# A change to a kernel

A Trainium2 kernel in Tile. Each change is traced through the code before it is run; then its result is given, and at the end why.

## The inputs

From the reference program:

~~~python
D_MODEL = 1024
BATCH = 1
SEQ = 256
DEPTH = 2
CHUNK = 64
Q_BLOCK = 128
N_GROUPS = 4
GROUP_WIDTH = D_MODEL // N_GROUPS
D_MIX = N_GROUPS * GROUP_WIDTH
HEAD_DIM = 64
N_HEADS_G = GROUP_WIDTH // HEAD_DIM
DIFF_D = HEAD_DIM // 2
Q_LORA = 256
KV_LORA = 128
QK_NOPE = 64
QK_ROPE = 32
V_HEAD = HEAD_DIM
ROPE_THETA = 10000.0
IDX_HEADS = 8
IDX_DIM = 32
TOPK_MAX = 256
BAND_CHUNKS = 8
REL_CLIP = 128
D_FF = 2816
N_EXPERTS = 8
TOP_K = 2
D_FF_EXPERT = 3584
N_DENSE = (DEPTH + 1) // 2
N_MOE = DEPTH // 2
EPS = 1e-6
IN_LAYOUT = (
    ('a_q', N_HEADS_G * 2 * DIFF_D), ('a_k', N_HEADS_G * 2 * DIFF_D), ('a_v', N_HEADS_G * 2 * DIFF_D),
    ('b_qd', Q_LORA), ('b_kvd', KV_LORA), ('b_kr', QK_ROPE),
    ('c_q', GROUP_WIDTH), ('c_k', GROUP_WIDTH), ('c_v', GROUP_WIDTH),
    ('c_qi', IDX_HEADS * IDX_DIM), ('c_ki', IDX_DIM), ('c_wi', IDX_HEADS),
    ('d_q', GROUP_WIDTH), ('d_k', GROUP_WIDTH), ('d_v', GROUP_WIDTH),
)
DEPTH_2 = 1
N_HEADS_NA = 8
GRID_W = 64
def setup_inputs(seed=0):
    out = dict(first_inputs(seed))
    for name, value in second_inputs(seed + 1).items():
        if name != "x":
            out[name + "_2"] = value
    return out
def setup_inputs(seed=0):
    import zlib
    import numpy as np
    out = dict(_drawn_inputs(seed))
    spreads = {}
    factors = {'mla_q_norm_g': 8.0, 'band_rel_bias': 2.978, 'ffn2_post_g_2': 3.524}
    for name, (base, spread) in spreads.items():
        noise = np.random.default_rng([zlib.crc32(name.encode()), seed]).standard_normal(out[name].shape)
        drawn = base * np.exp(spread * noise) if base else spread * noise
        out[name] = jnp.asarray(drawn.astype(out[name].dtype))
    for name, factor in factors.items():
        out[name] = (out[name] * factor).astype(out[name].dtype)
    return out
~~~

## The kernel

This version passes the check below. Parts that the changes do not touch are left out, as marked.

~~~python
import math
from contextlib import ExitStack
import concourse.bass as bass
import concourse.tile as tile
from concourse import mybir
from concourse._compat import with_exitstack
F32 = mybir.dt.float32
F32R = mybir.dt.float32r
BF16 = mybir.dt.bfloat16
I32 = mybir.dt.int32
AF = mybir.ActivationFunctionType
ALU = mybir.AluOpType
AX = mybir.AxisListType
D = 1024
T = 128
NEG = -1e30
EPS = 1e-6
D_IN = 3016
D_FF = 2816
FFE = 3584
NE = 8
ADA = 6 * D
W_IN_BLOCKS = ((1696, 2208), (2208, 2504), (1184, 1696), (768, 1184), (0, 512), (512, 768), (2504, 3016))
FF_BLOCKS = ((0, 256),) + tuple((a, a + 512) for a in range(256, D_FF, 512))
FFE_BLOCKS = tuple((a, a + 512) for a in range(0, FFE, 512))
QKV_BLOCKS = tuple((i * 512, i * 512 + 512) for i in range(6))
HALVES = ((0, 512), (512, 1024))
CST_ATT = 4 * 128 + 4 * 256 + 128 + 256
CST_LC = 512
STAGES = 4
MOE_EXTRA = 4
FFN_EXTRA = 4
CST_GEN = 128 * 5 + 128
def up_granules(blocks):
    return [(kg * 4, 4, c0, c1) for c0, c1 in blocks for kg in range(2)]
def down_granules(blocks):
    return [(c0 // 128, (c1 - c0) // 128, n0, n1) for c0, c1 in blocks for n0, n1 in HALVES]
def out_granules():
    return [(kg * 4, 4, n0, n1) for kg in range(2) for n0, n1 in HALVES]
PLANS = {
# ... lines 41 to 49 left out
OFFS = {}
# ... lines 51 to 56 left out
COLS = {}
# ... lines 58 to 63 left out
NCOLS = _n
ROW_GM0, ROW_GF0, ROW_GM1, ROW_GF1, ROW_FIN, ROW_P1, ROW_PM, ROW_P2, ROW_OG = range(9)
@with_exitstack
def kernel_body(ctx: ExitStack, tc: tile.TileContext, a: dict, out: bass.AP):
    nc = tc.nc
    PS = bass.MemoryType.PSUM
    per = ctx.enter_context(tc.tile_pool(name="per", bufs=1))
    stp = ctx.enter_context(tc.tile_pool(name="stp", bufs=STAGES))
    spl = ctx.enter_context(tc.tile_pool(name="spl", bufs=4))
    wk = ctx.enter_context(tc.tile_pool(name="wk", bufs=2))
    psum = ctx.enter_context(tc.tile_pool(name="psum", bufs=4, space=PS))
    def hps(name="hps"):
        return psum.tile([T, 512], F32, tag="h", name=name, bufs=2)
    def pps(name="pps"):
        return psum.tile([T, 512], F32, tag="pj", name=name, bufs=2)
    def aps(name="aps"):
        return psum.tile([T, 512], F32, tag="acc", name=name)
    def small(shape, dt=F32, name="sm", bufs=2):
        return wk.tile(shape, dt, tag=f"{name}{shape[1]}", name=name, bufs=bufs)
    cols = per.tile([T, NCOLS], F32, name="cols")
    nc.scalar.dma_start(cols, a["cols"])
    gen = per.tile([T, CST_GEN], F32, name="gen")
    nc.scalar.dma_start(gen, a["cst_gen"])
    x = [per.tile([T, D], F32, name=f"x{t}") for t in range(2)]
# ... lines 88 to 95 left out
    def col(name):
        s, e = COLS[name]
        return cols[:, s:e]
    extra = {"pool": None, "n": 0, "free": 0}
    def wload(key, flat, i, base=0, pool=None, tag="st"):
        k0, nk, c0, c1 = PLANS[key][i]
        w = c1 - c0
        o = base + OFFS[key][0][i]
        if pool is None:
            pool = stp
            if extra["pool"] is not None:
                extra["n"] += 1
                if extra["n"] > STAGES and extra["n"] % 2:
                    pool, tag = extra["pool"], "sx"
        st = pool.tile([T, 2048], F32, tag=tag, name=tag)
        nc.sync.dma_start(st[:, :nk * w], flat[o:o + T * nk * w].rearrange("(p f) -> p f", p=T))
        return st, nk, w
    def stages(pool):
        extra["pool"] = pool
        extra["n"] = 0
    def wsplit(ld, pool=None, pre=""):
        st, nk, w = ld
        res = []
        for k in range(0, nk, 2):
            n = min(2, nk - k)
            hi = (pool or spl).tile([T, 1024], F32R, tag=pre + "hi", name="hi")
            lo = (pool or spl).tile([T, 1024], F32R, tag=pre + "lo", name="lo")
            src = st[:, k * w:(k + n) * w]
            nc.scalar.copy(hi[:, :n * w], src)
            nc.vector.tensor_tensor(lo[:, :n * w], src, hi[:, :n * w].bitcast(F32), op=ALU.subtract)
            for j in range(n):
                res.append((hi[:, j * w:(j + 1) * w], lo[:, j * w:(j + 1) * w]))
        return res
    def mm3(ps, xh, xl, wh, wl, start, stop):
        nc.tensor.matmul(ps, xh, wh, start=start, stop=False)
        nc.tensor.matmul(ps, xh, wl, start=False, stop=False)
        nc.tensor.matmul(ps, xl, wh, start=False, stop=stop)
    def split_to(hi, lo, src):
        nc.scalar.copy(hi, src)
        nc.vector.tensor_tensor(lo, src, hi.bitcast(F32), op=ALU.subtract)
    def rsqrt(v, y, u, z, r, scale):
        nc.vector.tensor_scalar(y.bitcast(I32), v.bitcast(I32), -0.5, float(0x5F3759DF), op0=ALU.mult, op1=ALU.add)
        def residue():
            if v.shape[-1] == 1:
                nc.vector.scalar_tensor_tensor(u, y, y, v, op0=ALU.mult, op1=ALU.mult)
            else:
                nc.vector.tensor_tensor(u, y, y, op=ALU.mult)
                nc.vector.tensor_tensor(u, u, v, op=ALU.mult)
# ... lines 144 to 150 left out
    def sum_tile(k):
        return small([T, 8], name=f"rs{k}")
    def rstd(s, parts, n, scale=1.0):
        v, y, u, z, r = (s[:, i:i + 1] for i in range(2, 7))
        if parts == 2:
            nc.vector.scalar_tensor_tensor(v, s[:, 0:1], n * EPS, s[:, 1:2], op0=ALU.add, op1=ALU.add)
        else:
            nc.vector.tensor_scalar(v, s[:, 0:1], n * EPS, None, op0=ALU.add)
        rsqrt(v, y, u, z, r, scale * math.sqrt(n))
        return r
    def rms(parts, n, k, scale=1.0):
        s = sum_tile(k)
        for i, p in enumerate(parts):
            j = wk.tile([T, p.shape[-1]], BF16, tag="junk", name="junk", bufs=2, padded_shape=[T, 512])
            nc.scalar.activation(j, p, AF.Square, accum_out=s[:, i:i + 1])
        return rstd(s, len(parts), n, scale)
    def halves(v):
        return [v[:, 0:512], v[:, 512:1024]]
    def norm_y(t):
        r = rms(halves(x[t]), D, f"x{t}")
        y = wk.tile([T, D], F32, tag="y", name="y", bufs=2)
        for h in range(2):
            nc.vector.tensor_scalar(halves(y)[h], halves(x[t])[h], r, None, op0=ALU.mult)
        return y
    def hT_tiles():
        return [(wk.tile([T, 8, T], F32R, tag="hT", name="hTh", bufs=4),
                 wk.tile([T, 8, T], F32R, tag="hT", name="hTl", bufs=4)) for _ in range(2)]
    def norm_tr(t, y):
        ps = []
        for c in range(0, 8, 4):
            p = hps("trn")
            for j in range(4):
                nc.tensor.transpose(p[:, j * T:(j + 1) * T], y[:, (c + j) * T:(c + j + 1) * T], ident)
            ps.append(p)
        return ps
    def norm_ev(t, y, ps, hT, gain, shift=None):
        for c, p in zip((0, 4), ps):
            full = y[:, c * T:(c + 4) * T].rearrange("p (a b) -> p a b", a=4)
            for j in range(4):
                src, dst, g = p[:, j * T:(j + 1) * T], full[:, j, :], gain[:, c + j:c + j + 1]
                b = None if shift is None else shift[:, c + j:c + j + 1]
                if j % 2:
                    if b is None:
                        nc.scalar.activation(dst, src, AF.Copy, scale=g)
                    else:
                        nc.scalar.activation(dst, src, AF.Identity, scale=g, bias=b)
                elif b is None:
                    nc.vector.tensor_scalar(dst, src, g, None, op0=ALU.mult)
                else:
                    nc.vector.tensor_scalar(dst, src, g, b, op0=ALU.mult, op1=ALU.add)
            split_to(hT[t][0][:, c:c + 4, :], hT[t][1][:, c:c + 4, :], full)
    def scaled_hT(t, hT, gain):
        for h in range(2):
            p = hps("trx")
            for j in range(4):
                nc.tensor.transpose(p[:, j * T:(j + 1) * T], halves(x[t])[h][:, j * T:(j + 1) * T], ident)
            for j in range(4):
                c, src = 4 * h + j, p[:, j * T:(j + 1) * T]
                g = gain[:, c:c + 1]
                nc.scalar.activation(hT[t][0][:, c, :], src, AF.Copy, scale=g)
                nc.vector.scalar_tensor_tensor(hT[t][1][:, c, :], src, g, hT[t][0][:, c, :].bitcast(F32),
                                               op0=ALU.mult, op1=ALU.subtract)
    def row_rstd(t, k):
        return rms(halves(x[t]), D, f"{k}{t}")
    def norm_hT(t, hT, gain, shift=None):
        y = norm_y(t)
        norm_ev(t, y, norm_tr(t, y), hT, gain, shift)
    s_col = per.tile([T, 8], F32, name="s_col")
    nc.scalar.activation(s_col, col("c"), AF.Silu)
    s_rep = wk.tile([T, 8, T], F32, tag="hT", name="s_rep", bufs=4)
    nc.vector.tensor_copy(s_rep, s_col.unsqueeze(2).to_broadcast([T, 8, T]))
    mods = {}
    def ada(l, sec, on_pe=()):
        base = l * OFFS["ada"][1]
        if on_pe:
            acc = wk.tile([T, D], F32, tag="hT", name="adacc", bufs=4)
        else:
            acc = wk.tile([T, D], F32, tag="y", name="adacc", bufs=2)
        p = [aps(f"adp{h}") for h in range(2)] if on_pe else None
        first = True
# ... lines 231 to 252 left out
        m = per.tile([T, 8], F32, name=f"mod{l}_{sec}")
        mods[l, sec] = m
        if on_pe:
            for h in range(2):
                nc.tensor.matmul(p[h], ones, halves(acc)[h], start=False, stop=True)
            for h in range(2):
                jk = wk.tile([T, 512], BF16, tag="junk", name="adj", bufs=2)
# ... lines 260 to 275 left out
    def load_row(r):
        row = wk.tile([T, D], F32, tag="row", name="row", bufs=2)
        nc.scalar.dma_start(row, a["rows"][r:r + 1, :].to_broadcast([T, D]))
        return row
    def project(hT, key, flat, bi, base=0):
        p = [pps(f"pj{t}") for t in range(2)]
        for kg in range(2):
            ld = wload(key, flat, 2 * bi + kg, base=base)
            w = ld[2]
            ws = wsplit(ld)
            for t in range(2):
                for k in range(4):
                    kk = kg * 4 + k
                    mm3(p[t][:, :w], hT[t][0][:, kk, :], hT[t][1][:, kk, :], *ws[k], kk == 0, kk == 7)
        return [q[:, :w] for q in p]
# ... lines 291 to 293 left out
        def step(kg, t):
            if kg not in ws:
                ws[kg] = [wsplit(wload("w_out", flat, kg * 2 + n, base=base)) for n in range(2)]
            if acc[t] is None:
                acc[t] = [aps(f"o{t}{n}") for n in range(2)]
            for n in range(2):
                for k in range(4):
                    kk = kg * 4 + k
                    mm3(acc[t][n], oT[t][0][:, kk, :], oT[t][1][:, kk, :], *ws[kg][n][k], kk == 0, kk == 7)
            if kg == 1:
                post(t, acc[t])
        return step
    def gated_residual(row):
        def post(t, acc):
            for n in range(2):
                xs = halves(x[t])[n]
                nc.vector.tensor_tensor(acc[n], acc[n], halves(row)[n], op=ALU.mult)
                nc.vector.tensor_tensor(xs, acc[n], xs, op=ALU.add)
        return post
    def normed_residual(row, scale=1.0):
        def post(t, acc):
            r = rms(acc, D, f"p{t}", scale)
            for n in range(2):
                xs = halves(x[t])[n]
                nc.vector.scalar_tensor_tensor(acc[n], acc[n], r, halves(row)[n], op0=ALU.mult, op1=ALU.mult)
                nc.vector.tensor_tensor(xs, acc[n], xs, op=ALU.add)
        return post
    def dense_ffn(hT, w1, w3, w2, post, hook=None, r=None):
        with ExitStack() as es:
            fp = es.enter_context(tc.tile_pool(name="ffp", bufs=2, reuse_waits="tile"))
            stages(es.enter_context(tc.tile_pool(name="ffx", bufs=FFN_EXTRA, reuse_waits="tile")))
# ... lines 325 to 327 left out
            def transposes(b, g, t):
                nw = (FF_BLOCKS[b][1] - FF_BLOCKS[b][0]) // T
                p = hps("gtr")
                for j in range(nw):
                    nc.tensor.transpose(p[:, j * T:(j + 1) * T], g[t][:, j * T:(j + 1) * T], ident)
                gh = fp.tile([T, 512], F32R, tag=f"gh{t}", name="gh")
                gl = fp.tile([T, 512], F32R, tag=f"gl{t}", name="gl")
                split_to(gh[:, :nw * T], gl[:, :nw * T], p[:, :nw * T])
                return gh, gl
            prev = None
            for b in range(nb + 1):
                gT = [None, None]
                if b < nb:
                    w = FF_BLOCKS[b][1] - FF_BLOCKS[b][0]
                    hs = []
                    for wi, flat in enumerate((w1, w3)):
# ... lines 344 to 353 left out
                        if wi == 0:
                            for t in range(2):
                                s = fp.tile([T, 512], F32, tag="s", name="s", bufs=3)
                                nc.scalar.activation(s[:, :w], p[t][:, :w], AF.Silu, scale=r[t] if r else 1.0)
                                hs.append(s)
                        else:
                            g = []
                            for t in range(2):
                                gg = fp.tile([T, 512], F32, tag="g", name="g", bufs=4)
# ... lines 363 to 390 left out
    def softmax(t, nk, hs, logits, bias, lg):
        nh = len(hs)
        nm = small([T, nh], name="nm", bufs=3)
        sm = small([T, nh], name="sme", bufs=3)
        rc = small([T, nh], name="rc", bufs=3)
        for i, h in enumerate(hs):
            nc.vector.tensor_tensor_reduce(lg[:, i, :nk], logits(h), bias(h), op0=ALU.add, op1=ALU.min,
                                           scale=-1.0, scalar=3e38, accum_out=nm[:, i:i + 1])
            nc.scalar.activation(lg[:, i, :nk], lg[:, i, :nk], AF.Exp, bias=nm[:, i:i + 1], scale=-1.0,
                                 accum_out=sm[:, i:i + 1])
        nc.vector.reciprocal(rc, sm)
        return rc, sm
    ev = [0]
    def evac(dst, src, act=2):
        ev[0] += 1
        if ev[0] % act:
            nc.scalar.copy(dst, src)
        else:
            nc.vector.tensor_copy(dst, src)
    def transpose_p(ap, pt, lg, idx, nk):
        nkc = nk // T
        per_bank = 4 // nkc
        for i0 in range(0, len(idx), per_bank):
            sub = idx[i0:i0 + per_bank]
            p = hps("ptr")
            for j, i in enumerate(sub):
                for kc in range(nkc):
                    s = (j * nkc + kc) * T
                    nc.tensor.transpose(p[:, s:s + T], lg[:, i, kc * T:(kc + 1) * T], ident)
            evac(pt[:, i0:i0 + len(sub), :nkc, :],
                 p[:, :len(sub) * nk].rearrange("p (a b c) -> p a b c", a=len(sub), b=nkc))
    def pv(po, pt, heads, v, nk):
        nkc = nk // T
        for i, h in enumerate(heads):
            for kc in range(nkc):
                nc.tensor.matmul(po[:, i, :], pt[:, i, kc, :], v(h, kc), start=kc == 0, stop=kc == nkc - 1)
    def per_head(v, n):
        return v.unsqueeze(2).to_broadcast([T, v.shape[-1], n])
    def put_oT(oT, t, ch, o, gcol=None):
        n = o.shape[-1] // T
        p = hps("otr")
        for c in range(n):
            nc.tensor.transpose(p[:, c * T:(c + 1) * T], o[:, c * T:(c + 1) * T], ident)
        src = p[:, :n * T].rearrange("p (c q) -> p c q", c=n)
        if gcol is not None:
            f = o.rearrange("p (c q) -> p c q", c=n)
            nc.scalar.activation(f, src, AF.Copy, scale=gcol)
            src = f
        split_to(oT[t][0][:, ch:ch + n, :], oT[t][1][:, ch:ch + n, :], src)
    def mix1(l, hT, hook, post):
        base = l * OFFS["w_in"][1]
        with tc.tile_pool(name="ap", bufs=1, reuse_waits="tile") as ap:
            att = ap.tile([T, CST_ATT], F32, tag="att", name="att")
            nc.scalar.dma_start(att, a["cst_att"])
            oT = [(ap.tile([T, 8, T], F32R, name=f"oTh{t}"), ap.tile([T, 8, T], F32R, name=f"oTl{t}"))
                  for t in range(2)]
            NK = (128, 256)
            def alibi(t, h):
                return att[:, h * 128:(h + 1) * 128] if t == 0 else att[:, 512 + h * 256:512 + (h + 1) * 256]
            def mask(t):
                return att[:, 1536:1664] if t == 0 else att[:, 1664:1920]
            def dba(t, h):
                return dbias[:, h * 128:(h + 1) * 128] if t == 0 else dbias[:, 512 + h * 256:512 + (h + 1) * 256]
            def nat(bi, w, tag="nat", pad=512):
                p = project(hT, "w_in", a["w_in"], bi, base=base)
                r = []
                for t in range(2):
                    n = ap.tile([T, w], F32, tag=tag, name=f"nat{bi}{t}", bufs=4 if tag == "nat" else 2,
                                padded_shape=[T, pad])
                    nc.scalar.copy(n, p[t])
                    r.append(n)
                hook(bi)
                return r
            def qT_from(srcs, scale, name):
                q = ap.tile([T, 2, 256], F32, tag="qT", name=name, bufs=2)
                for t in range(2):
                    p = hps("qtr")
                    for c in range(2):
                        nc.tensor.transpose(p[:, c * T:(c + 1) * T], srcs[t][:, c * T:(c + 1) * T], ident)
                    nc.scalar.activation(q[:, :, t * T:(t + 1) * T],
                                         p[:, :256].rearrange("p (c q) -> p c q", c=2), AF.Copy, scale=scale)
                return q
            def kbd_from(srcs, name):
                kb = ap.tile([T, 2, 2, 256], F32, tag="kbd", name=name, bufs=4)
                nc.gpsimd.memset(kb, 0.0)
                for t in range(2):
                    p = hps("ktr")
                    for c in range(2):
                        nc.tensor.transpose(p[:, c * T:(c + 1) * T], srcs[t][:, c * T:(c + 1) * T], ident)
                    pc = p[:, :256].rearrange("p (c q) -> p c q", c=2)
                    for g in range(2):
                        evac(kb[g * 64:(g + 1) * 64, :, g, t * T:(t + 1) * T], pc[g * 64:(g + 1) * 64])
                return kb
            def kbd4_from(srcs, name):
                kb = ap.tile([T, 4, 256], F32, tag="kbd", name=name, bufs=4)
                nc.gpsimd.memset(kb, 0.0)
                p = hps("ktr4")
                for t in range(2):
                    nc.tensor.transpose(p[:, t * T:(t + 1) * T], srcs[t], ident)
                for g in range(4):
                    evac(kb[g * 32:(g + 1) * 32, g, :], p[g * 32:(g + 1) * 32, :256])
                return kb
            def pair_logits(t, qT, kb):
                nk = NK[t]
                cache = {}
                def f(h):
                    hp, i = divmod(h, 2)
                    if hp not in cache:
                        p = aps("lgp")
                        nc.tensor.matmul(p[:, :2 * nk].rearrange("p (a b) -> p a b", a=2),
                                         qT[:, hp, t * T:(t + 1) * T], kb[:, hp, :, :nk], start=True, stop=True)
                        cache[hp] = p
                    return cache[hp][:, i * nk:(i + 1) * nk]
                return f
            def lgt(n=4):
                return ap.tile([T, n, 256], F32, tag="lg", name="lg", bufs=2)
            def ptt():
                return ap.tile([T, 2, 2, T], F32, tag="pT", name="pT", bufs=3)
            def onat():
                return ap.tile([T, 256], F32, tag="k1", name="onat", bufs=4)
            def finish(t, ch, lg, rc, v):
                nk = NK[t]
                po = aps("po")[:, :256].rearrange("p (h e) -> p h e", h=4)
                for i in (0, 2):
                    pt = ptt()
                    transpose_p(ap, pt, lg, [i, i + 1], nk)
                    pv(po[:, i:i + 2, :], pt, [i, i + 1], v, nk)
                o = onat()
                nc.vector.tensor_tensor(o.rearrange("p (h e) -> p h e", h=4), po, per_head(rc, 64), op=ALU.mult)
                put_oT(oT, t, ch, o)
            pend = [None]
            def unit(S, P):
                S()
                if pend[0] is not None:
                    pend[0]()
                pend[0] = P
            def flush():
                pend[0]()
                pend[0] = None
            def head_unit(t, ch, logits, bias, v, pre=None):
                nk = NK[t]
                st = {}
                def S():
                    lg = lgt()
                    if pre is not None:
                        pre(lg)
                    st["lg"] = lg
                    st["rc"], _ = softmax(t, nk, range(4), logits(), bias(lg), lg)
                def P():
                    finish(t, ch, st["lg"], st["rc"], v)
                return S, P
            a1 = nat(4, 512)
            a2 = nat(5, 256, "natv", 256)
            lamv = ap.tile([T, 160], F32, tag="k1", name="lamv", bufs=4, padded_shape=[T, 256])
# ... lines 545 to 562 left out
            def a_unit(t, c):
# ... lines 564 to 568 left out
                    def alog(i):
                        k = i // per_b
                        if k not in cache:
                            p = aps("alg")
                            nc.tensor.matmul(p.rearrange("p (a b) -> p a b", a=per_b), qTa[:, c, t * T:(t + 1) * T],
                                             kba[c][:, k * per_b:(k + 1) * per_b, :nk], start=True, stop=True)
                            cache[k] = p
                        i = i % per_b
                        return cache[k][:, i * nk:(i + 1) * nk]
# ... lines 578 to 580 left out
                def P():
# ... lines 582 to 595 left out
                    pv(po[:, 2 * c:2 * c + 2, :], pt, range(2),
                       lambda i, kc: a2[kc][:, (c * 2 + i) * 64:(c * 2 + i + 1) * 64], nk)
                    if c == 0:
                        return
# ... lines 600 to 604 left out
                    for h in range(4):
                        j = wk.tile([T, 64], BF16, tag="junk", name="junk", bufs=2, padded_shape=[T, 512])
# ... lines 607 to 620 left out
            for t in range(2):
                krep = ap.tile([T, 4, 32], F32, tag="k1", name="krep", bufs=4, padded_shape=[T, 8, 32])
# ... lines 623 to 626 left out
            for t in range(2):
# ... lines 628 to 630 left out
                sc = ap.tile([T, 256], F32, tag="k1", name="sc", bufs=4)
                first = True
                for c in range(2):
                    nh = 512 // nk
                    for g0 in range(0, 4, nh):
# ... lines 636 to 638 left out
                        rl = ap.tile([T, 512], F32, tag="rl", name="rl", bufs=2)
                        nc.scalar.activation(rl, p, AF.Relu)
                        for g in range(nh):
                            h = c * 4 + g0 + g
                            nc.vector.scalar_tensor_tensor(sc[:, :nk], rl[:, g * nk:(g + 1) * nk], wi[:, h:h + 1],
                                                           mask(t) if first else sc[:, :nk],
                                                           op0=ALU.mult, op1=ALU.add)
                            first = False
                for _ in range(8):
                    m8 = small([T, 8], name="m8")
# ... lines 649 to 653 left out
            ust = stp.tile([T, 2048], F32, tag="st", name="ust")
# ... lines 655 to 658 left out
            qTb = ap.tile([96, 4, 256], F32, tag="kbd", name="qTb", bufs=4)
            kTb = ap.tile([96, 4, 256], F32, tag="kbd", name="kTb", bufs=4)
            vb = []
            def bc(v, n):
                return v.unsqueeze(1).to_broadcast([T, n, v.shape[-1]])
            for t in range(2):
                rp = rope[:, t * 64:(t + 1) * 64]
                cosd, sind = rp[:, 0:32], rp[:, 32:64]
                qy = ap.tile([T, 384], F32, tag="bq", name="qy", bufs=4)
# ... lines 668 to 674 left out
                qyT = ap.tile([T, 384], F32, tag="bq", name="qyT", bufs=4)
                gq = col(f"qn{l}")
                for c in range(3):
                    g = gq[:, c:c + 1] if c < 2 else col(f"kvn{l}")
                    nc.scalar.activation(qyT[:, c * T:(c + 1) * T], p[:, c * T:(c + 1) * T], AF.Copy, scale=g)
                pq = hps("uqp")
# ... lines 681 to 684 left out
                qn = ap.tile([T, 4, 96], F32, tag="bq", name="qn", bufs=4)
                kn = ap.tile([T, 4, 96], F32, tag="bq", name="kn", bufs=4)
                vt = ap.tile([T, 4, 64], F32, tag="vb", name="vb", bufs=2)
# ... lines 688 to 692 left out
                r1 = ap.tile([T, 4, 32], F32, tag="r1", name="r1", bufs=1)
                r2 = ap.tile([T, 4, 32], F32, tag="r2", name="r2", bufs=1)
# ... lines 695 to 709 left out
                def make():
                    nk = NK[t]
                    cache = {}
                    def blog(h):
                        hp, i = divmod(h, 2)
                        if hp not in cache:
                            cache[hp] = aps("blg")
                        sl = cache[hp][:, i * nk:(i + 1) * nk]
                        nc.tensor.matmul(sl, qTb[:, h, t * T:(t + 1) * T], kTb[:, h, :nk], start=True, stop=True)
                        return sl
                    return blog
                return make
            for t in range(2):
                unit(*head_unit(t, 2, b_logits(t), lambda lg, t=t: (lambda h: mask(t)),
                                lambda h, kc: vb[kc][:, h, :]))
            c1 = nat(2, 512)
            qTc = qT_from([c[:, 0:256] for c in c1], 0.125, "qTc")
            kbc = kbd_from([c[:, 256:512] for c in c1], "kbc")
            def c_unit(t):
                nk = NK[t]
                def pre(lg):
                    for h in range(4):
                        nc.vector.tensor_tensor(lg[:, h, :nk], alibi(t, h), sels[t][:, :nk], op=ALU.add)
                return head_unit(t, 4, lambda: pair_logits(t, qTc, kbc), lambda lg: (lambda h: lg[:, h, :nk]),
                                 lambda h, kc: c2[kc][:, h * 64:(h + 1) * 64], pre)
            unit(*c_unit(0))
            d1 = nat(6, 512)
            qTd = qT_from([c[:, 40:296] for c in c3], 0.125, "qTd")
            kbd = kbd_from([c[:, 0:256] for c in d1], "kbdd")
            dbias = stp.tile([T, 2048], F32, tag="st", name="dbias")
            nc.sync.dma_start(dbias[:, 0:4 * 384], a["dbias"][l])
            def d_unit(t):
                return head_unit(t, 6, lambda: pair_logits(t, qTd, kbd), lambda lg: (lambda h: dba(t, h)),
                                 lambda h, kc: d1[kc][:, 256 + h * 64:256 + (h + 1) * 64])
            step = out_proj(oT, a["w_out"], l * OFFS["w_out"][1], post)
            unit(*d_unit(0))
# ... lines 746 to 752 left out
    def moe_gather(mp, rnd, e, posm, yh, yl, gain, shift):
        oh = []
        ps = [hps("gat") for _ in range(2)]
        for t in range(2):
            o = mp.tile([T, T], F32R, tag=f"oh{t}", name="oh")
            pcol = posm[t][:, e:e + 1]
            if rnd:
                pc2 = small([T, 1], name="pc2")
                nc.vector.tensor_scalar(pc2, pcol, float(-T), None, op0=ALU.add)
                pcol = pc2
            nc.vector.tensor_scalar(o, iota, pcol, None, op0=ALU.is_equal)
            oh.append(o)
            for n in range(2):
                for i, src in enumerate((yh[t], yl[t])):
                    nc.tensor.matmul(ps[n], o, src[:, n * 512:(n + 1) * 512], start=t + i == 0, stop=t + i == 2)
        xg = mp.tile([T, D], F32, tag="xg", name="xg", bufs=1)
        for n in range(2):
            nc.scalar.copy(halves(xg)[n], ps[n])
        xh = wk.tile([T, 8, T], F32R, tag="hT", name="xeh", bufs=4)
        xl = wk.tile([T, 8, T], F32R, tag="hT", name="xel", bufs=4)
        for c in range(0, 8, 4):
            p = hps("xtr")
            for j in range(4):
                nc.tensor.transpose(p[:, j * T:(j + 1) * T], xg[:, (c + j) * T:(c + j + 1) * T], ident)
            full = xg[:, c * T:(c + 4) * T].rearrange("p (a b) -> p a b", a=4)
            for j in range(4):
                nc.vector.tensor_scalar(full[:, j, :], p[:, j * T:(j + 1) * T], gain[:, c + j:c + j + 1],
                                        shift[:, c + j:c + j + 1], op0=ALU.mult, op1=ALU.add)
            split_to(xh[:, c:c + 4, :], xl[:, c:c + 4, :], full)
        p = hps("ohT")
        for t in range(2):
            nc.tensor.transpose(p[:, t * T:(t + 1) * T], oh[t].bitcast(F32), ident)
        ohT = mp.tile([T, 256], F32R, tag="ohT", name="ohT")
        nc.scalar.copy(ohT, p[:, :256])
        return xh, xl, ohT
    def moe_pass(mp, rnd, gate, posm, yh, yl, accs, grow, gain, shift, ld_fn, split_fn):
        nb = len(FFE_BLOCKS)
        def gather(e):
            return moe_gather(mp, rnd, e, posm, yh, yl, gain, shift)
        def scatter(e, acc, ohT):
            for n in range(2):
                sl = slice(n * 512, n * 512 + 512)
                eh = mp.tile([T, 512], F32R, tag="eh", name="eyh")
                el = mp.tile([T, 512], F32R, tag="el", name="eyl")
                split_to(eh, el, acc[n])
                for t in range(2):
# ... lines 799 to 801 left out
                    if rnd or e == NE - 1:
                        tmp = mp.tile([T, 512], F32, tag="s", name="est")
                        nc.vector.scalar_tensor_tensor(tmp, p, gate[t][:, e:e + 1], grow[:, sl],
                                                       op0=ALU.mult, op1=ALU.mult)
                        nc.vector.tensor_tensor(x[t][:, sl], x[t][:, sl], tmp, op=ALU.add)
                    elif e == 0:
                        nc.vector.tensor_scalar(accs[t][:, sl], p, gate[t][:, e:e + 1], None, op0=ALU.mult)
                    else:
                        nc.vector.scalar_tensor_tensor(accs[t][:, sl], p, gate[t][:, e:e + 1], accs[t][:, sl],
                                                       op0=ALU.mult, op1=ALU.add)
        def transposes(g):
            p = hps("egt")
            for j in range(4):
                nc.tensor.transpose(p[:, j * T:(j + 1) * T], g[:, j * T:(j + 1) * T], ident)
            gh = mp.tile([T, 512], F32R, tag="gh", name="egh")
            gl = mp.tile([T, 512], F32R, tag="gl", name="egl")
            split_to(gh, gl, p)
            return gh, gl
        def down(acc, e, b, g):
            for n in range(2):
                ws = split_fn(ld_fn("e2", "e2", 2 * b + n, e))
                for k in range(4):
                    mm3(acc[n], g[0][:, k * T:(k + 1) * T], g[1][:, k * T:(k + 1) * T], *ws[k],
                        b == 0 and k == 0, b == nb - 1 and k == 3)
        nxt = gather(0)
        prev = None
        done = None
        for e in range(NE):
            xh, xl, ohT = nxt
            acc = [aps(f"eo{n}") for n in range(2)]
            for b in range(nb):
                s = None
                gT = None
                for wi, nm in enumerate(("e1", "e3")):
                    p = pps(f"eh{wi}")
                    for kg in range(2):
                        ws = split_fn(ld_fn("e1", nm, 2 * b + kg, e))
                        for k in range(4):
                            kk = kg * 4 + k
                            mm3(p, xh[:, kk, :], xl[:, kk, :], *ws[k], kk == 0, kk == 7)
                        if wi == 0 and kg == 0 and prev is not None:
                            gT = transposes(prev[0])
                    if wi == 0:
                        s = mp.tile([T, 512], F32, tag="s", name="es")
                        nc.scalar.activation(s, p, AF.Silu)
                    else:
                        g = mp.tile([T, 512], F32, tag="g", name="eg")
                        nc.vector.tensor_tensor(g, s, p, op=ALU.mult)
                if prev is not None:
                    down(prev[1], prev[2], prev[3], gT)
                if done is not None and b == 1:
                    scatter(*done)
                    done = None
                if b == 0 and e > 0:
                    done = (e - 1, prev[1], prev[4])
                prev = (g, acc, e, b, ohT)
                if b == nb - 3 and e + 1 < NE:
                    nxt = gather(e + 1)
                if rnd == 0 and e == NE - 1 and b == 3:
                    for t in range(2):
                        nc.vector.tensor_tensor(accs[t], accs[t], grow, op=ALU.mult)
                        nc.vector.tensor_tensor(x[t], x[t], accs[t], op=ALU.add)
        down(prev[1], prev[2], prev[3], transposes(prev[0]))
        scatter(prev[2], prev[1], prev[4])
    def moe():
        gain, shift = mods[1, 4], mods[1, 3]
        with tc.tile_pool(name="mo", bufs=1, reuse_waits="tile") as mo:
            yh = [mo.tile([T, D], F32R, name=f"yh{t}") for t in range(2)]
            yl = [mo.tile([T, D], F32R, name=f"yl{t}") for t in range(2)]
            router = mo.tile([T, 8, NE], F32, name="router")
            nc.scalar.dma_start(router, a["router"].rearrange("(c p) n -> p c n", p=T))
            rgain = mo.tile([T, 8, NE], F32, name="rgain")
            nc.vector.tensor_tensor(rgain, router, gain.unsqueeze(2).to_broadcast([T, 8, NE]), op=ALU.mult)
            p = hps("rb")
            for c in range(8):
                nc.tensor.matmul(p[:8, 0:1], router[:, c, :], shift[:, c:c + 1], start=c == 0, stop=c == 7)
            rbias = mo.tile([8, 1], F32, name="rbias")
            nc.scalar.copy(rbias, p[:8, 0:1])
            sel, gate, posm = [], [], []
            for t in range(2):
                y = norm_y(t)
                keep = mo.tile([T, 8, T], F32, tag="keep", name="keep")
                for c in range(0, 8, 4):
                    p = hps("trr")
                    for j in range(4):
                        nc.tensor.transpose(p[:, j * T:(j + 1) * T], y[:, (c + j) * T:(c + j + 1) * T], ident)
                    evac(keep[:, c:c + 4, :], p.rearrange("p (a b) -> p a b", a=4))
                p = pps("rl")
                for c in range(8):
                    nc.tensor.matmul(p[:8, :T], rgain[:, c, :], keep[:, c, :], start=c == 0, stop=c == 7)
                lt = mo.tile([8, T], F32, tag="lt", name="lt", bufs=2)
                nc.vector.tensor_scalar(lt, p[:8, :T], rbias, None, op0=ALU.add)
                p = pps("rlt")
                nc.tensor.transpose(p[:, :8], lt, ident[:8, :8])
                lr = mo.tile([T, 8], F32, name=f"rlog{t}")
                nc.vector.tensor_copy(lr, p[:, :8])
                m8 = small([T, 8], name="rm8")
# ... lines 899 to 904 left out
                s = mo.tile([T, 8], F32, name=f"sel{t}")
                nc.vector.tensor_scalar(s, wkk, -3.3e38, None, op0=ALU.is_lt)
                split_to(yh[t], yl[t], y)
                nm = small([T, 1], name="rnm")
                nc.vector.tensor_scalar(nm, m8[:, 0:1], -1.0, None, op0=ALU.mult)
# ... lines 910 to 915 left out
                g = mo.tile([T, 8], F32, name=f"gate{t}")
                nc.vector.scalar_tensor_tensor(g, ex, e2, s, op0=ALU.mult, op1=ALU.mult)
                sel.append(s)
                gate.append(g)
            for t in range(2):
                p = hps("cum")
# ... lines 922 to 924 left out
                pm = mo.tile([T, 8], F32, name=f"posm{t}")
                nc.vector.tensor_tensor(pm, p[:, :8], sel[t], op=ALU.mult)
                posm.append(pm)
            accs = [wk.tile([T, D], F32, tag="y", name=f"macc{t}", bufs=2) for t in range(2)]
            p = hps("cnt")
            nc.tensor.matmul(p[:, :8], ones, sel[0], start=True, stop=False)
            nc.tensor.matmul(p[:, :8], ones, sel[1], start=False, stop=True)
            mx = mo.tile([T, 1], F32, name="mx")
            nc.vector.tensor_reduce(mx, p[:, :8], axis=AX.X, op=ALU.max)
            mxi = mo.tile([T, 1], I32, name="mxi")
            nc.vector.tensor_copy(mxi, mx)
            early = {}
            for key, nm, i in (("e1", "e1", 0), ("e1", "e1", 1), ("e1", "e3", 0), ("e1", "e3", 1)):
                early[nm, i] = wload(key, a[nm], i)
            split = {k: wsplit(early[k]) for k in (("e1", 0), ("e1", 1))}
            most = nc.values_load(mxi[0:1, 0:1], min_val=0, max_val=256)
            grow = mods[1, 5]
            with tc.If(most > T):
                with tc.tile_pool(name="mq", bufs=1) as mq:
                    moe_pass(mq, 1, gate, posm, yh, yl, accs, grow, gain, shift,
                             lambda key, nm, i, e: wload(key, a[nm], i, base=e * OFFS[key][1], pool=mq, tag="ovs"),
                             lambda ld: wsplit(ld, pool=mq, pre="ov"))
            def load(key, nm, i, e):
                k = (nm, i)
                if e == 0 and k in split:
                    return split.pop(k)
                if e == 0 and k in early:
                    return early.pop(k)
                return wload(key, a[nm], i, base=e * OFFS[key][1])
            with tc.tile_pool(name="mp", bufs=2, reuse_waits="tile") as mp:
                with tc.tile_pool(name="mx", bufs=MOE_EXTRA, reuse_waits="tile") as mxp:
                    stages(mxp)
                    moe_pass(mp, 0, gate, posm, yh, yl, accs, grow, gain, shift, load,
                             lambda ld: ld if isinstance(ld, list) else wsplit(ld))
                    stages(None)
    def mix2(hT, r, then):
        with tc.tile_pool(name="bp", bufs=1, reuse_waits="tile") as ap:
            lc = ap.tile([T, 512], F32, name="lc")
            nc.scalar.dma_start(lc, a["cst_lc"])
            oT = [(ap.tile([T, 8, T], F32R, name=f"o2h{t}"), ap.tile([T, 8, T], F32R, name=f"o2l{t}"))
                  for t in range(2)]
            pend = [None]
            def unit(S, P):
                S()
                if pend[0] is not None:
                    pend[0]()
                pend[0] = P
            po = {}
            vs = []
            def project_nat(bi, dst=None):
                p = project(hT, "qkv", a["qkv"], bi)
                res = []
                for t in range(2):
                    n = ap.tile([T, 512], F32, tag="v2" if dst else "nat", name=f"n2{bi}{t}", bufs=4)
                    nc.scalar.activation(n, p[t], AF.Copy, scale=r[t])
                    res.append(n)
                return res
            def make_unit(g4, t, qT, kb, b3, v):
                grp, hf = divmod(g4, 2)
                st = {}
                def S():
                    cache = {}
                    def lgf(i):
                        hp, j = divmod(i, 2)
                        if hp not in cache:
                            p = aps("lg2")
                            nc.tensor.matmul(p.rearrange("p (a b) -> p a b", a=2), qT[:, hp, t * T:(t + 1) * T],
                                             kb[:, hp, :, :], start=True, stop=True)
                            cache[hp] = p
                        return cache[hp][:, j * 256:(j + 1) * 256]
                    lg = ap.tile([T, 4, 256], F32, tag="lg", name="lg2", bufs=3)
                    st["lg"] = lg
                    st["rc"], _ = softmax(t, 256, range(4), lgf, lambda i: b3[:, t, i, :], lg)
                def P():
                    lg, rc = st["lg"], st["rc"]
                    pt = ap.tile([T, 4, 2, T], F32, tag="pT", name="pT2", bufs=2)
                    transpose_p(ap, pt, lg, list(range(4)), 256)
                    p = aps("po2")[:, :256].rearrange("p (h e) -> p h e", h=4)
                    pv(p, pt, range(4), lambda i, kc: v[kc][:, (hf * 4 + i) * 64:(hf * 4 + i + 1) * 64], 256)
                    if hf == 0:
                        po[t] = ap.tile([T, 512], F32, tag="po", name="po", bufs=3), sum_tile(f"o{t}")
# ... lines 1006 to 1008 left out
                    j = wk.tile([T, 256], BF16, tag="junk", name="junk", bufs=2, padded_shape=[T, 512])
# ... lines 1010 to 1016 left out
            og = ap.tile([T, D], F32, name="og")
# ... lines 1018 to 1020 left out
            def post(t, acc):
                res(t, acc)
                then(t)
# ... lines 1024 to 1027 left out
            for g4 in range(4):
# ... lines 1029 to 1033 left out
                st = stp.tile([T, 2048], F32, tag="st", name="bst")
# ... lines 1035 to 1041 left out
                qT = ap.tile([T, 2, 256], F32, tag="q2", name="q2", bufs=2)
                kb = ap.tile([T, 2, 2, 256], F32, tag="k2", name="k2", bufs=2)
# ... lines 1044 to 1059 left out
    hT = hT_tiles()
# ... lines 1061 to 1064 left out
    for t in range(2):
        if t:
            tr.append(norm_tr(1, ys[1]))
        norm_ev(t, ys[t], tr[t], hT, mods[0, 1], mods[0, 0])
    def chain(*fs):
        def post(t, acc):
            fs[0](t, acc)
            for f in fs[1:]:
                f(t)
        return post
    def mix_hook(todo):
        def hook(bi):
            if todo and bi in (0, 3, 2):
                ada(*todo.pop(0))
        return hook
    def ffn_hook(todo):
        def hook(b):
            if todo and b > 0:
                ada(*todo.pop(0))
        return hook
    def lazy_norm(gain, shift):
        box = []
        def f(t):
            if not box:
                box.append(hT_tiles())
            norm_hT(t, box[0], gain(), shift() if shift else None)
        return f, box
    norm_f0, h_f0 = lazy_norm(lambda: mods[0, 4], lambda: mods[0, 3])
    norm_m1, h_m1 = lazy_norm(lambda: mods[1, 1], lambda: mods[1, 0])
    mix1(0, hT, mix_hook([(0, 2), (0, 4), (0, 3)]),
         chain(lambda t, acc: gated_residual(mods[0, 2])(t, acc), norm_f0))
    dense_ffn(h_f0[0], a["f1"], a["f3"], a["f2"],
              chain(lambda t, acc: gated_residual(mods[0, 5])(t, acc), norm_m1),
              ffn_hook([(0, 5), (1, 1), (1, 0), (1, 2), (1, 4), (1, 3)]))
    mix1(1, h_m1[0], mix_hook([(1, 5)]), lambda t, acc: gated_residual(mods[1, 2])(t, acc))
    moe()
    fin = load_row(ROW_FIN)
    def deferred(gain, k):
        hT, r = [], [None, None]
        def f(t):
            if not hT:
                hT.extend(hT_tiles())
            scaled_hT(t, hT, gain)
            r[t] = row_rstd(t, k)
        return f, hT, r
    fgain = per.tile([T, 8], F32, name="fgain")
    nc.vector.tensor_tensor(fgain, col("fin"), col("pre1"), op=ALU.mult)
    hT, r1 = hT_tiles(), []
# ... lines 1113 to 1125 left out
    dense_ffn(h_f2, a["h1"], a["h3"], a["h2"],
              chain(normed_residual(load_row(ROW_P2), 0.5),
                    lambda t: nc.sync.dma_start(out[t * T:(t + 1) * T, :], x[t])), r=r_f2)
def _constants():
    import numpy as np
# ... lines 1131 to 1156 left out
def _t5_bucket(rel):
    import numpy as np
    n = np.abs(rel)
    large = 8 + (np.log(np.maximum(n, 1).astype(np.float32) / np.float32(8))
                 / np.float32(math.log(1024 / 8)) * np.float32(8)).astype(np.int32)
    large = np.minimum(large, 15)
    return np.where(rel > 0, 16, 0) + np.where(n < 8, n, large)
def _pack(w, key):
    import numpy as np
    parts = []
    for k0, nk, c0, c1 in PLANS[key]:
        parts.append(w[k0 * 128:(k0 + nk) * 128, c0:c1].reshape(nk, 128, c1 - c0).transpose(1, 0, 2).reshape(-1))
    return np.concatenate(parts)
def _layout(inp):
# ... lines 1171 to 1174 left out
    def cv(v):
        return v.reshape(-1, 128).T
# ... lines 1177 to 1179 left out
    cc += [np.tile(i["diff_norm_g"][l], 2)[:, None] for l in range(2)]
# ... lines 1181 to 1221 left out
def kernel(**inputs):
# ... lines 1223 to 1227 left out
    for name, v in _layout(inputs).items():
        arrays[f"in_{name}_dram"] = v
        aps[name] = nc.dram_tensor(f"in_{name}_dram", v.shape, mybir.dt.from_np(v.dtype), kind="ExternalInput").ap()
    out = nc.dram_tensor("out_0_dram", (256, D), F32, kind="ExternalOutput").ap()
# ... lines 1232 to 1236 left out
~~~

## The check

Each version is built for the chip and then run in the instruction-level simulator with its race detector on. The run must end, and the outputs must be finite and agree with the reference within bounds. A version can fail by a data race, a semaphore race, a deadlock, NaN or inf, wrong values, a read of memory that it has not written, or a refusal by the build. The simulator fills memory that was never written with NaN and refuses most reads of bytes that still belong to an earlier tile. Tile gives a tile its slot at its first write; tiles of one tag take their slots in the order in which the code first writes them, while other ready work may be reordered; a deadlock over slots is found when the kernel is built.

## Change 1, to the kernel above

~~~diff
--- before.py
+++ after.py
@@ -28,7 +28,7 @@
 CST_ATT = 4 * 128 + 4 * 256 + 128 + 256
 CST_LC = 512
 STAGES = 4
-MOE_EXTRA = 4
+MOE_EXTRA = 5
 FFN_EXTRA = 4
 CST_GEN = 128 * 5 + 128
 def up_granules(blocks):
@@ -785,7 +785,7 @@
         ohT = mp.tile([T, 256], F32R, tag="ohT", name="ohT")
         nc.scalar.copy(ohT, p[:, :256])
         return xh, xl, ohT
-    def moe_pass(mp, rnd, gate, posm, yh, yl, accs, grow, gain, shift, ld_fn, split_fn):
+    def moe_pass(mp, rnd, gate, posm, yh, yl, accs, grow, gain, shift, ld_fn, split_fn, first=None):
         nb = len(FFE_BLOCKS)
         def gather(e):
             return moe_gather(mp, rnd, e, posm, yh, yl, gain, shift)
@@ -823,7 +823,7 @@
                 for k in range(4):
                     mm3(acc[n], g[0][:, k * T:(k + 1) * T], g[1][:, k * T:(k + 1) * T], *ws[k],
                         b == 0 and k == 0, b == nb - 1 and k == 3)
-        nxt = gather(0)
+        nxt = first or gather(0)
         prev = None
         done = None
         for e in range(NE):
@@ -937,8 +937,9 @@
             for key, nm, i in (("e1", "e1", 0), ("e1", "e1", 1), ("e1", "e3", 0), ("e1", "e3", 1)):
                 early[nm, i] = wload(key, a[nm], i)
             split = {k: wsplit(early[k]) for k in (("e1", 0), ("e1", 1))}
+            grow = mods[1, 5]
+            first = moe_gather(mo, 0, 0, posm, yh, yl, gain, shift)
             most = nc.values_load(mxi[0:1, 0:1], min_val=0, max_val=256)
-            grow = mods[1, 5]
             with tc.If(most > T):
                 with tc.tile_pool(name="mq", bufs=1) as mq:
                     moe_pass(mq, 1, gate, posm, yh, yl, accs, grow, gain, shift,
@@ -955,7 +956,7 @@
                 with tc.tile_pool(name="mx", bufs=MOE_EXTRA, reuse_waits="tile") as mxp:
                     stages(mxp)
                     moe_pass(mp, 0, gate, posm, yh, yl, accs, grow, gain, shift, load,
-                             lambda ld: ld if isinstance(ld, list) else wsplit(ld))
+                             lambda ld: ld if isinstance(ld, list) else wsplit(ld), first)
                     stages(None)
     def mix2(hT, r, then):
         with tc.tile_pool(name="bp", bufs=1, reuse_waits="tile") as ap:
~~~

### Trace

1. The diff, hunk by hunk.
 - `MOE_EXTRA` goes 4 → 5: tag "sx" of pool "mx" gains one `[T, 2048]` F32 buffer.
 - `moe_pass` gains `first=None`.
 - `nxt = first or gather(0)` replaces `nxt = gather(0)`.
 - `moe` moves `grow = mods[1, 5]` up and calls `moe_gather(mo, 0, 0, ...)` before `values_load`. It touches "hT" of wk, PSUM "h", and new tags oh0, oh1, xg, ohT in mo.
 - The main `moe_pass` receives `first`.

2. Data of the early gather. It reads `posm`, `yh`, `yl`, `gain` and `shift`, all bound above it under those names. `rnd` is 0, so `pcol` stays `posm[t][:, 0:1]`, as expert 0 of the main pass had. The overflow pass changes only x and its own tiles in the printed lines, not yh, yl or posm. The tuple `(xh, xl, ohT)` is truthy, and `xh, xl, ohT = nxt` unpacks it in the same order. `grow` is a Python name for a tile; moving it emits nothing. The values agree.

3. Engines. The gather's matmuls write `ps[n]`, 512 F32 columns or one 2 KiB bank, and ScalarE or VectorE evacuate it. No GpSimd instruction touches PSUM. Accumulation starts at t=0, i=0 (0) and stops at t=1, i=1 (2), one group per bank. No new operand is illegal.

4. Does holding `first` across the If starve tag "hT", with 4 slots? `first` holds 2. The overflow pass, without `first`, gathers expert 0 into the other 2. At b = 7-3 = 4 it gathers expert 1, whose `xh` has no free slot. Its release must come from expert 0's blocks 5 and 6. Those need the "h", "pj", "ovhi", "ovlo" and "ovs" slots. The blocked gather's "h" tiles are freed by `nc.scalar.copy(halves(xg)[n], ps[n])`, by the VectorE writes into xg and by the ohT copy; none reads hT. Blocks 5 and 6 can therefore run ahead, then xh and xl are freed. At the middle expert 3 and last expert 7 the same two slots turn over. In the main pass `first` plus expert 1 make 4. No cycle follows from the printed lines.

5. Tags inside mo, bufs=1. Each of oh0, oh1, xg, ohT is first written once; later gathers use mq or mp. The `ohT` of `first` is read by `scatter` of expert 0, and mo is still open then. That closes on scope.

6. Space: growth is 6144 bytes in mo (oh0 512, oh1 512, xg 4096, ohT 1024) and 8192 in mx. Bytes per partition follow, printed tiles only, small ones padded to 32.
 - per: gen 3072, x 8192, s_col 32, eight mods 256, fgain 32 = 11584, with `cols` left out.
 - stp: 4 × 8192 = 32768.
 - spl: hi 4 × 4096 and lo 4 × 4096 = 32768.
 - wk: y 8192, hT 16384, row 8192, junk 2048 = 34816, with all `small` tags left out.
 - Subtotal: 111936.

7. mo: yh and yl 16384, router 256, rgain 256, rbias 32, keep 4096, lt 1024, rlog/sel/gate/posm 256, mx and mxi 64 = 22368. With the new 6144 it is 28512. Running total: 140448.

8. mp, bufs=2: oh0 and oh1 2048, xg (bufs=1) 4096, ohT 2048, and eh, el, s, g, gh, gl at 4096 each = 24576, in all 32768. Its gather tags stay, since experts 1 to 7 still call `moe_gather(mp, ...)`. mx: 5 × 8192 = 40960. Total: 140448 + 32768 + 40960 = 214176.

9. Limit. The Trainium skill's SBUF page gives 224 KiB active less 16 KiB descriptor scratch, about 208 KiB = 212992 bytes. The total exceeds it by about 1,200 before `cols`, the wk smalls and the omitted lines are counted. Before the change the same sum is 199840, leaving about 13,000, below the growth of 14336. Could mq and mp share room? mq (34816) closes before mp opens and is already out of the sum. per, stp, spl, wk, mo, mp and mx are all open together through nested `with` blocks, so `reuse_waits="tile"` has no closed pool among them to draw on. The suspicion stands.

10. Left-out lines of moe, moe_pass and scatter can only add bytes to this sum.

11. Weighing. Values, PSUM groups and the hT slots close. The simultaneous SBUF pools exceed the usable partition on every schedule, and this is met while building. The margin is small and the limit is stated as approximate, which leaves the doubt. The forecast is a refusal for lack of space when mx opens.

Verdict before the run: the build refuses it (chance of passing: 12 in 100).

### Result

The version was refused by the build.

~~~text
ValueError: Not enough space for pool "mx" with 40 kb per partition, max_allocated=0 in MemoryType.SB. There was 35.71875 kb per partition left
  Pool allocated at kernel.py:956
  line 1234, in kernel: kernel_body(tc, aps, out)
~~~

## Trying a fix

Step 9 found this: five 8192-byte buffers give pool "mx" its 40 kb, against 35.71875 kb left, a shortage of 4384 bytes. Sharing one gather tile set in `mo`, with two `ohT` buffers, frees 7168 bytes and keeps both aims of the change.

~~~diff
--- before.py
+++ after.py
@@ -783,11 +783,11 @@
         for t in range(2):
             nc.tensor.transpose(p[:, t * T:(t + 1) * T], oh[t].bitcast(F32), ident)
-        ohT = mp.tile([T, 256], F32R, tag="ohT", name="ohT")
+        ohT = mp.tile([T, 256], F32R, tag="ohT", name="ohT", bufs=2)
         nc.scalar.copy(ohT, p[:, :256])
         return xh, xl, ohT
-    def moe_pass(mp, rnd, gate, posm, yh, yl, accs, grow, gain, shift, ld_fn, split_fn, first=None):
+    def moe_pass(mp, rnd, gate, posm, yh, yl, accs, grow, gain, shift, ld_fn, split_fn, first=None, gp=None):
         nb = len(FFE_BLOCKS)
         def gather(e):
-            return moe_gather(mp, rnd, e, posm, yh, yl, gain, shift)
+            return moe_gather(gp or mp, rnd, e, posm, yh, yl, gain, shift)
         def scatter(e, acc, ohT):
             for n in range(2):
@@ -957,5 +957,5 @@
                     stages(mxp)
                     moe_pass(mp, 0, gate, posm, yh, yl, accs, grow, gain, shift, load,
-                             lambda ld: ld if isinstance(ld, list) else wsplit(ld), first)
+                             lambda ld: ld if isinstance(ld, list) else wsplit(ld), first, mo)
                     stages(None)
     def mix2(hT, r, then):
~~~

`mp` loses 8192 bytes and `mo` gains 1024, so 43744 bytes remain for the 40960 of "mx". `mq` grows by 1024 but opens before `mp` and fits. `oh0` and `oh1` now have one buffer; each is transposed within its own gather. Two `ohT` buffers cover the late scatter. The remaining risk is the overflow pass, which keeps only two free "hT" slots while `first` is held; no cycle shows there. Chance of passing: 80 in 100.

The patched version deadlocked.

~~~text
DeadlockException: Deadlock detected!
Tile hi_14223 (needed by I-14225, InstTensorCopy from kernel.py::124) is waiting for a slot of tag 'hi' (without tag= or offset=, a tile's tag is its name) of pool 'spl' (bufs=4); all of that tag's slots are held by hi_5202, hi_5206, hi_5210, hi_5214.
Tile row_23068 (needed by I-23069, InstDMACopy from kernel.py::278) is waiting for a slot of tag 'row' (without tag= or offset=, a tile's tag is its name) of pool 'wk' (bufs=2); all of that tag's slots are held by row_22946, row_3996.
Tile st_14322 (needed by I-14323, InstDMACopy from kernel.py::111) is waiting for a slot of tag 'st' (without tag= or offset=, a tile's tag is its name) of pool 'stp' (bufs=4); all of that tag's slots are held by st_14266, st_14297, st_5198, st_5200.
[cut]
~~~

### A second try, on top of the first

The space fault is gone, and a deadlock that it hid shows. `hi_5202` to `hi_5214` fill tag "hi" of `spl`: two early granules, two tiles each, made by `split`. Only expert 0's first matmuls of the main pass free them, so `hi_14223` and `st_14322`, with early loads `st_5198` and `st_5200` still held, wait behind those matmuls. Their tiles `eh0` follow the overflow pass's "pj" tiles, so that pass is likely what stalls; the cut part would name it. The change makes `first` hold two of four "hT" slots across `tc.If`. The overflow pass then has only the other two. A repair can give the overflow pass its four operand slots back. `mq` has room, as `mp` and "mx" are not yet open.

~~~diff
--- before.py
+++ after.py
@@ -769,6 +769,7 @@
         for n in range(2):
             nc.scalar.copy(halves(xg)[n], ps[n])
-        xh = wk.tile([T, 8, T], F32R, tag="hT", name="xeh", bufs=4)
-        xl = wk.tile([T, 8, T], F32R, tag="hT", name="xel", bufs=4)
+        hp = mp if rnd else wk
+        xh = hp.tile([T, 8, T], F32R, tag="hT", name="xeh", bufs=4)
+        xl = hp.tile([T, 8, T], F32R, tag="hT", name="xel", bufs=4)
         for c in range(0, 8, 4):
             p = hps("xtr")
~~~

The overflow pass turns over four slots of its own, as it did before the change, and `first` no longer takes part in it. `mq` grows by 16384 to 52224 bytes, against about 68320 free when it opens, and the later pools keep their places. Post-If gathers remain ordered behind the overflow pass by tag "h". The doubt is the cut message: the stall at the If is inferred, and another tile could be its root. Chance of passing: 66 in 100.

The patched version passed the check.

The run confirms that overflow slots of its own remove the deadlock; it was not run on a chip. The patch cures both faults and keeps the fifth buffer and the early gather. It gives up the second `oh0` and `oh1` buffers of the main pass. Try 1's "no cycle shows there" is false: that version deadlocked. Try 2 speaks of a deadlock that the space fault hid, but change 1 itself was refused before any deadlock over slots could be reported, so that it has the same one is inferred. Which tile stalled first stays inferred, and the second `ohT` slot was not tested alone.

## Why change 1 failed

Pools open together add up, and the limit is the one step 9 takes from the Trainium skill's SBUF page. Before the change 42720 bytes stood free for an mx of 32768, a slack of 9952. The growth is 6144 + 8192 = 14336. For space alone, by this arithmetic, either addition alone would fit; neither was run alone.

The second rule concerns slots. Tiles held across `tc.If` are lost to the pass inside it. Before the change all four "hT" slots turned over inside the overflow pass, so `nxt = gather(e + 1)` at `b == nb - 3` found two free.

On a chip. The build refuses this version, so no program exists and nothing reaches a chip.

The trace in hindsight. The forecast of a refusal was right. Steps 6 to 9 decided it. Counted only from printed tiles, they leave about 212,800 − 173216, or about 39,600 bytes, for mx. The message gives 36576, so `cols`, the small tags and left-out tiles account for about 3,000. The result settles the doubt over the small margin.

Step 4 asked the right question but left out a wait. The ohT copy does free its "h" tile, but in the failing version mq has one ohT slot, and expert 0's ohT is read by `scatter` only at expert 1, `b == 1`. Expert 1's copy waits for that, so one of the two "h" slots stays held through blocks 5 and 6. The kernel before the change has that wait too and passed, so the wait alone makes no deadlock.

Its "No cycle follows" and step 11's claim that the hT slots close did not hold up in try 1, which kept the same two "hT" slots. Try 1 gave ohT two slots and still deadlocked. The patched version differs from it only in giving the overflow pass four operand slots in mq, and it passed. The two "hT" slots left beside `first` were therefore too few, though the full chain of waits was not shown.

To carry over. When a change deepens one pool and also allocates a helper's tiles in an enclosing pool, add both growths over all pools open together. Count the inner pool's copies of the same tags again if later calls still use them. When the helper's result is held across a conditional, count the slots left for the pass inside it as well.
